# A change to a kernel

A Trainium2 kernel in raw Bass. Each change is traced through the code before it is run; then its result is given, and at the end why.

## The inputs

From the reference program:

~~~python
D_MODEL = 1024
BATCH = 1
SEQ = 512
DEPTH = 2
EPS = 1e-6
HEAD_DIM = 64
Q_BLOCK = 128
LRU_WIDTH = 512
LRU_BLOCKS = 8
LRU_BLOCK = LRU_WIDTH // LRU_BLOCKS
CONV_WIDTH = 4
LRU_C = 8.0
NSA_HEADS = 8
NSA_KV_GROUPS = 2
NSA_HPG = NSA_HEADS // NSA_KV_GROUPS
CMP_LEN = 32
CMP_STRIDE = 16
CMP_HIDDEN = 128
SLC_LEN = 64
SLC_TOPN = 8
WIN = 512
FORCE_SCORE = 1e4
DSA_HEADS = 16
DSA_KV_HEADS = 2
DSA_HPG = DSA_HEADS // DSA_KV_HEADS
IDX_HEADS = 8
IDX_DIM = 64
IDX_TOPK_MAX = 256
D_FF = -(-8 * D_MODEL // (3 * 256)) * 256
NSA_Q = NSA_HEADS * HEAD_DIM
NSA_KV = NSA_KV_GROUPS * HEAD_DIM
IN0_SIZES = (LRU_WIDTH, LRU_WIDTH, NSA_Q, NSA_KV, NSA_KV, NSA_KV, NSA_KV, NSA_KV, NSA_KV, NSA_HEADS * 3)
IN0 = sum(IN0_SIZES)
MIX0 = LRU_WIDTH + NSA_Q
IN1_SIZES = (DSA_HEADS * HEAD_DIM, DSA_KV_HEADS * HEAD_DIM, DSA_KV_HEADS * HEAD_DIM, IDX_HEADS * IDX_DIM, IDX_DIM, IDX_HEADS)
IN1 = sum(IN1_SIZES)
MIX1 = DSA_HEADS * HEAD_DIM
A_WIDTH = D_MODEL // 2
CHUNK = 128
BLOCK = 128
def setup_inputs(seed=0):
    out = dict(first_inputs(seed))
    for name, value in second_inputs(seed + 1).items():
        if name != "x":
            out[name + "_2"] = value
    return out
def setup_inputs(seed=0):
    import zlib
    import numpy as np
    out = dict(_drawn_inputs(seed))
    spreads = {}
    factors = {'l0_norm_mix': 3.32,
     'l0_norm_ffn': 2.95,
     'l0_mod_b': 2.993,
     'l0_conv_b': 4.936,
     'l0_lru_ba': 8.0,
     'l0_lru_bx': 8.0,
     'l0_cmp_pe_k': 7.447,
     'l0_cmp_w1_k': 2.783,
     'l0_cmp_w2_k': 2.684,
     'l1_norm_mix': 3.877,
     'l1_norm_ffn': 2.92,
     'l1_mod_b': 4.042,
     'even_norm_g_2': 3.423,
     'even_b_in_2': 3.221,
     'even_v_ln_g_2': 8.0,
     'even_v_ln_b_2': 8.0,
     'even_b_s_2': 6.364,
     'even_conv_b_2': 3.26,
     'even_conv_ln_g_2': 16.002,
     'even_conv_ln_b_2': 16.433,
     'odd_norm_g_2': 8.0,
     'ffn_norm_g_2': 3.054,
     'ffn_conv_b_2': 3.133,
     'final_norm_g_2': 8.092}
    for name, (base, spread) in spreads.items():
        noise = np.random.default_rng([zlib.crc32(name.encode()), seed]).standard_normal(out[name].shape)
        drawn = base * np.exp(spread * noise) if base else spread * noise
        out[name] = jnp.asarray(drawn.astype(out[name].dtype))
    for name, factor in factors.items():
        out[name] = (out[name] * factor).astype(out[name].dtype)
    return out
~~~

## The kernel

This version passes the check below. Parts that the changes do not touch are left out, as marked.

~~~python
from contextlib import ExitStack
import numpy as np
import concourse.bass as bass
from concourse import mybir
F32 = mybir.dt.float32
F32R = mybir.dt.float32r
ALU = mybir.AluOpType
ACT = mybir.ActivationFunctionType
AX_X = mybir.AxisListType.X
P = 128
D = 1024
T = 512
KB = D // P
# ... lines 14 to 26 left out
IDX_HEADS = 8
TAPS_LRU, TAPS_CONV, TAPS_FFN = 4, 31, 3
RING = 4
# ... lines 30 to 37 left out
P_Q0 = P_AX + LC
P_AGATE = P_Q0 + 4
P_KS, P_KW, P_VS, P_VW = range(P_AGATE + LC, P_AGATE + LC + 4)
P_OUT0 = P_VW + 1
P_FFN0 = P_OUT0 + KB
# ... lines 43 to 51 stand in the diff
P_U = P_V2 + 4
P_OUT2 = P_U + 4
P_TAP = P_AG + 4
TAPS_WITH = {P_TAP + _n: taps for _n, taps in enumerate((2, 2, 2, 2, 2, 4, 2, 4, 4, 2))}
POOL_TAPS = sum(TAPS_WITH.values())
# ... lines 57 to 65 left out
assert all(p % 2 == 0 for p in (P_VS, P_V1, P_V2, P_V3))
# ... lines 67 to 75 left out
PAIR_AT = {}
for _p in range(MOD_UNTIL):
    if _p % 2 or _p in (P_AGATE, P_OUT0, P_OUT0 + 2):
        PAIR_AT[_p] = len(PAIR_AT)
assert len(PAIR_AT) == PAIRS and P_FFN0 % 2 == 0
# ... lines 81 to 87 stand in the diff
AT_ATTENTION = MOD_FIRST + 2 * (PAIR_AT[P_OUT0 - 1] + 1)
COLS = {}
_at = 0
for _name, _n in [
    ("c", KB), ("g0mix", KB), ("g0ffn", KB), ("g1mix", KB), ("g1ffn", KB), ("modb", 2 * MOD),
# ... lines 93 to 96 left out
]:
    COLS[_name] = _at
    _at += _n
N_COLS = _at
def build(nc, A):
    with ExitStack() as ctx:
# ... lines 103 to 112 left out
        bank = [ctx.enter_context(nc.psum_tensor(f"bank{n}", [P, 512], F32)) for n in range(8)]
# ... lines 114 to 118 left out
        h_hi = sb("h_hi", [P, KB, T], F32R)
        h_lo = sb("h_lo", [P, KB, T], F32R)
# ... lines 121 to 124 left out
        assert place[0] == mx
# ... lines 126 to 155 left out
        assert place[0] <= nc.sbuf_usable_end
# ... lines 157 to 197 left out
        q1 = g("q1", [P, KB, T], 0)
        qi = g("qi", [P, 4, T], 16)
        kiT = g("kiT", [P, T], 24)
        k1 = sb("k1", [P, T], at=mx)
# ... lines 202 to 243 left out
        panel_done = sem("panel_done")
        bank_free = sem("bank_free")
# ... lines 246 to 311 left out
        relu_ready = sem("relu_ready")
# ... lines 313 to 339 left out
        def taps_beside(p):
            start = 1 + sum(n for q, n in TAPS_WITH.items() if q < p)
# ... lines 342 to 355 left out
        ADD_AT = [SQ_AT[r] - KB * (r > 0) - sum(q < r for q in LAST_BY_PE) for r in range(12)]
        FOLDED = (5, 7, 8, 9)
        first, second = (h_hi, h_lo), (g_hi, g_lo)
# ... lines 359 to 382 left out
        assert len(PAIRS0) == N_PAIR
        def rows_of(b):
            return slice(HD * b, HD * b + HD)
        def q_of(run, pair, b):
            i, c, _ = pair
            return (q0, q1, q3)[run][rows_of(b), c, P * i:P * i + P]
        def k_of(run, pair, b):
# ... lines 390 to 393 left out
            return k1[rows_of(b), 0:n] if run == 1 else k3[rows_of(b), c, 0:n]
# ... lines 395 to 397 left out
        def v_of(run, pair, b, j):
            _, c, br = pair
            if run == 0:
                return vtok0[:, j, P * (br - 1) + HD * b:P * (br - 1) + HD * b + HD]
            if run == 1:
# ... lines 403 to 411 stand in the diff
        FIRST_OUT = (4, 0, 0)
        def group_of(run, n):
            return n // GROUP[run]
        def group_ended(run, n):
            return n >= 0 and n % GROUP[run] == GROUP[run] - 1
        def blocks_of(run, n, of):
            i = PAIRS1[n][0]
            both = sorted(TURNS[0] if i in TURNS[0] else TURNS[1])
            assert both[0] == min(PAIRS0[n][0], PAIRS0[n ^ 1][0])
# ... lines 421 to 428 left out
        def out_block(run, n, of):
            k = FIRST_OUT[run] + (PAIRS0, PAIRS1, PAIRS1)[run][n][1]
            return blocks_of(run, n, of[:, k, :].rearrange("p (i t) -> p i t", i=QB))
        def out_landed(run, k):
# ... lines 433 to 439 stand in the diff
            fixed = max(EARLY[run], 1)
            return bank[4 + b] if n < fixed else bank[own[(2 * (n - fixed) + b) % len(own)]]
        @block.sync
        def _(sp_):
# ... lines 444 to 448 left out
            def load_pair(m, after):
                sp_.wait_ge(mod_summed, after)
                sp_.dma_start(modraw[:, :, :], A["pairs"][m]).then_inc(mod_landed, 16)
# ... lines 452 to 461 left out
            sp_.dma_start(modraw[:, :, :], A["pairs"][0]).then_inc(mod_landed, 16)
# ... lines 463 to 480 left out
        def _(pool):
# ... lines 482 to 492 left out
            def weights(run, n):
                at = N_PAIR * run + n
                w, u = P * ((PAIRS0, PAIRS1, PAIRS1)[run][n][0] + 1), 2 * at % 64
                both = prob[:, PROB_SLOT[n % PROB_STEPS], :, 0:w]
                pool.wait_ge(factor_ready, at + 1)
                pool.tensor_tensor(both, both, stat[:, 2, u:u + 2].rearrange("p (b o) -> p b o", o=1)
                                   .broadcast_to((P, 2, w)), ALU.mult).then_inc(weights_ready, 1)
            def attention(run):
                for n in range(EARLY[run], N_PAIR):
                    weights(run, n)
                    if run == 0 and n in (8, 9, 10, 11):
                        recurrence_low(n - 8)
            def recurrence_low(c):
                pool.wait_ge(y_hi, c + 1)
                of = (2, 3, 0, 1)[c]
                pool.tensor_tensor(h_lo[:, of, :], ya[:, of, :], h_hi[:, of, :].bitcast(F32), ALU.subtract).then_inc(y_lo, 1)
            for n in range(KB // 2):
                pool.wait_ge(squares_ready, 2 * n + 2)
                pool.tensor_tensor(sq0[:, 2 * n, :], sq0[:, 2 * n, :], sq0[:, 2 * n + 1, :], ALU.add).then_inc(two_added, 1)
            split_from(0, P_OUT0 + 2)
            weights(0, 0)
            split_from(P_OUT0 + 2, 2)
# ... lines 515 to 524 stand in the diff
                        pool.tensor_tensor(score, irel[:, n % 4, 0:P * (i + 1)],
                                           mask[:, i, 0:P * (i + 1)] if hh == 0 else score, ALU.add).then_inc(idx_pool_added, 1)
            attention(1)
            split_from(P_OUT1 + RING, P_AG - P_OUT1 - RING)
            pool.wait_ge(layer2_landed, 48)
# ... lines 530 to 539 left out
            weights(2, 0)
            weights(2, 1)
            split_from(P_OUT3 + 2, 2)
            attention(2)
            split_from(P_OUT3 + RING, N_PANELS - P_OUT3 - RING)
        @block.tensor
        def _(pe):
# ... lines 547 to 568 left out
            def by_k(p, m_hi, m_lo, ready, ks):
                for k in ks:
                    pe.wait_ge(h_lo_ready, ready + k + 1)
                    for slot in range(p % RING, p % RING + 3):
                        if k == 0:
                            pe.wait_ge(lo_ready, p + slot - p % RING + 1)
                            if p >= RING:
                                pe.wait_ge(bank_free, p + slot - p % RING - RING + 1)
# ... lines 577 to 579 left out
                        if k == KB - 1:
                            m.then_inc(panel_done, 1)
            def panel(p, slot, m_hi, m_lo, nk=KB, moving=None):
                pe.wait_ge(lo_ready, p + 1)
                if not isinstance(p, int) or p >= RING:
                    pe.wait_ge(bank_free, p - RING + 1)
                for k in range(nk):
                    if moving is not None:
                        pe.wait_ge(moving[0], moving[1] + k + 1)
                    wh, wl = w_hi[:, slot, P * k:P * k + P], w_lo[:, slot, P * k:P * k + P]
                    m = three(bank[slot][:, :], wh, wl, m_hi[:, k, :], m_lo[:, k, :], k == 0, k == nk - 1)
                m.then_inc(panel_done, 1)
            def token_panels(p, beside=None):
                pe.wait_ge(lo_ready, p + 2)
                pe.wait_ge(bank_free, p - RING + 2)
                slot = p % RING
                m_hi, m_lo = second if p >= P_V3 else first
                for j in range(QB):
# ... lines 598 to 602 left out
                    if j == QB - 1:
                        m.then_inc(panel_done, 2)
                    if beside is not None:
                        beside(j)
            def panels(p0, n, m_hi, m_lo, nk=KB, moving=None, mods=False):
                with pe.Fori(0, n // 4) as it:
                    for j in range(4):
                        panel(it * 4 + (p0 + j), (p0 + j) % RING, m_hi, m_lo, nk, moving if j == 0 else None)
# ... lines 611 to 614 left out
                for p in range(p0 + n // 4 * 4, p0 + n):
                    panel(p, p % RING, m_hi, m_lo, nk)
                    if mods:
                        with_mods(p)
            def two_first(p, m_hi, m_lo, size, f):
                for ks in (range(size - 1), range(size - 1, size)):
                    for q in (p, p + 1):
                        at = q % RING
                        if ks[0] == 0:
                            pe.wait_ge(lo_ready, q + 1)
                            pe.wait_ge(bank_free, q - RING + 1)
# ... lines 626 to 629 left out
                        if ks[0]:
                            m.then_inc(panel_done, 1)
# ... lines 632 to 664 left out
            def ffn(layer, p0, r):
                f, p = FC * layer, p0
                up, down = UP_FROM[layer], DOWN_FROM[layer]
                for n, size in enumerate(PARTS):
                    begun = 0
                    if n == 0 and r in FOLDED:
                        panel(p, p % RING, *up, moving=(h_lo_ready, KB * H_OF[r]))
                        column_sums(r)
                        panel(p + 1, (p + 1) % RING, *up)
                        spread(r, bank[5], QB)
                        begun = 2
                    elif n == 0:
                        by_k(p, *up, KB * H_OF[r], range(KB))
                        panel(p + 3, (p + 3) % RING, *up)
# ... lines 679 to 689 left out
                    f += size
            def attention(run, p_out, last_panels=None):
                pairs_, at = (PAIRS0, PAIRS1, PAIRS1)[run], N_PAIR * run
                def scores(n):
# ... lines 694 to 699 stand in the diff
                        pe.wait_ge(masked_ready, 2 * (at + n) + 2 - len(SCORE_BANKS[run]))
                    w = P * (pairs_[n][0] + 1)
                    for b in range(2):
                        pe.matmul(score_bank(run, n, b)[:, 0:w], q_of(run, pairs_[n], b), k_of(run, pairs_[n], b),
# ... lines 704 to 731 left out
                def out_part(p, ks):
                    slot, (m_hi, m_lo) = p % RING, OUT_IN[run]
                    if ks[0] == 0:
                        pe.wait_ge(lo_ready, p + 1)
                        pe.wait_ge(bank_free, p - RING + 1)
# ... lines 737 to 741 left out
                    if ks[-1] == KB - 1:
                        m.then_inc(panel_done, 1)
                if last_panels is not None:
                    last_panels(lambda j: scores(j // 2) if j in range(0, 2 * EARLY[run], 2) else None)
                for n in range(EARLY[run], SCORES_AHEAD):
                    scores(n)
                for n in range(N_PAIR):
                    if n + SCORES_AHEAD < N_PAIR:
                        scores(n + SCORES_AHEAD)
# ... lines 751 to 772 left out
            by_k(0, h_hi, h_lo, 0, (0, 1, 2, 3))
            first_batch(2)
            first_batch(3)
            by_k(0, h_hi, h_lo, 0, (4, 5, 6, 7))
# ... lines 777 to 793 left out
            def gate_products():
                pe.wait_ge(gate_split, 2)
                for k in range(KB):
                    m = three(bank[5][0:24, :], wg_hi[:, k, :], wg_lo[:, k, :], h_hi[:, k, :], h_lo[:, k, :],
# ... lines 798 to 826 left out
            for p in range(3, P_VS):
                panel(p, p % RING, h_hi, h_lo)
# ... lines 829 to 835 left out
                elif p == 5:
                    pe.wait_ge(lsig_ready, 2)
                    gate_products()
                elif p == 6:
                    pe.wait_ge(gate_sig, 1)
                    hidden(1)
                elif p == 7:
                    pe.wait_ge(hid_ready, 2)
                    lru_gates(1)
                elif p == 8:
                    pe.wait_ge(lsig_ready, 4)
                    hidden_and_gates_turned()
                elif p == 9:
                    pe.wait_ge(hid_copied, 1)
                    second_layer()
                elif p == 10:
                    pe.wait_ge(cmp_ready, 1)
                    pe.wait_ge(bank_free, P_AGATE)
                    compressed_scores()
                elif p == 11:
                    pe.wait_ge(cs_added, 1)
                    lru_gates(2)
                elif p == 12:
                    pe.wait_ge(lsig_ready, 6)
                    lru_gates(3)
                elif p == 14:
# ... lines 862 to 864 left out
            def last_panels(beside):
                token_panels(P_VS, beside)
                with_mods(P_VS)
                with_mods(P_VW)
                pe.wait_ge(bank_free, P_OUT0)
            attention(0, P_OUT0, last_panels)
            for p in range(P_OUT0 + 2, P_OUT0 + KB):
                panel(p, p % RING, h_hi, h_lo)
                with_mods(p)
            rstd(1)
            ffn(0, P_FFN0, 1)
            rstd(2)
            by_k(P_QI, h_hi, h_lo, KB * H_OF[2], range(KB))
# ... lines 878 to 884 stand in the diff
                    pe.wait_ge(relu_ready, 2 * m - 2)
                for b in range(2):
                    rows_ = slice(HD * b, HD * b + HD)
                    pe.matmul(bank[4 + 2 * (m % 2) + b][:, 0:P * (i + 1)], qi[rows_, c, P * i:P * i + P],
# ... lines 889 to 900 stand in the diff
            for k_range in (range(KB - 1), range(KB - 1, KB)):
                for p in (P_AG, P_AG + 1):
                    slot = p % RING
                    if k_range[0] == 0:
                        pe.wait_ge(lo_ready, p + 1)
                        pe.wait_ge(bank_free, p - RING + 1)
                    for k in k_range:
                        pe.wait_ge(h_lo_ready, KB * H_OF[5] + k + 1)
                        m = three(bank[slot][:, :], w_hi[:, slot, P * k:P * k + P], w_lo[:, slot, P * k:P * k + P],
                                  h_hi[:, k, :], h_lo[:, k, :], k == 0, k == KB - 1)
                    if k_range[0]:
                        m.then_inc(panel_done, 1)
            column_sums_twice()
            def k_blocks(p, ks, ready):
                slot = p % RING
                if ks[0] == 0:
                    pe.wait_ge(lo_ready, p + 1)
                    pe.wait_ge(bank_free, p - RING + 1)
                for k in ks:
                    if ready:
                        pe.wait_ge(y_lo, LC + k + 1)
                    m = three(bank[slot][:, :], w_hi[:, slot, P * k:P * k + P], w_lo[:, slot, P * k:P * k + P],
                              h_hi[:, k, :], h_lo[:, k, :], k == 0, k == KB - 1)
                    if k == KB - 1:
                        m.then_inc(panel_done, 1)
# ... lines 926 to 929 left out
            panels(P_AG + 3, 5, h_hi, h_lo)
            def taps_of_chunk3(ks):
                pe.wait_ge(diag_ready, 1)
                pe.wait_ge(rb4_ready, 1)
                pe.wait_ge(bank_free, P_V2)
# ... lines 935 to 949 left out
            for p in range(P_U, P_OUT2):
                panel(p, p % RING, h_hi, h_lo)
# ... lines 952 to 954 left out
            for c in range(4):
                pe.wait_ge(bank_free, P_U + c + 1)
# ... lines 957 to 985 left out
            panels(P_OUT2 + 4, KB - 4, h_hi, h_lo)
            ffn(2, P_FFN2, 7)
            for p in range(P_Q3, P_V3):
                panel(p, p % RING, g_hi, g_lo, moving=(h_lo_ready, KB * H_OF[8]) if p == P_Q3 else None)
                if p == P_Q3:
                    column_sums(8)
                elif p == P_Q3 + 1:
# ... lines 993 to 996 left out
            def last_panels(beside):
                token_panels(P_OUT3 - 2, beside)
                pe.wait_ge(bank_free, P_OUT3)
            pe.wait_ge(rot_done, 2 * KB)
            attention(2, P_OUT3, last_panels)
# ... lines 1002 to 1005 left out
        def _(act):
            def split_hi(p, slot=None, landed=None):
                if isinstance(p, int):
                    if p >= N_PANELS:
                        return
                    slot, landed = p % RING, 16 * (p // RING + 1)
                act.wait_ge(raw_landed[slot], landed)
                if not isinstance(p, int) or p >= RING:
                    act.wait_ge(panel_done, p - RING + 1)
                act.activation(w_hi[:, slot, :], raw[:, slot, :], ACT.Copy).then_inc(hi_ready, 1)
            def split_hi_loop(it, p):
                split_hi(it * 4 + p, p % RING, it * 16 + 16 * (p // RING + 1))
# ... lines 1018 to 1021 left out
            def take_root(r, width=D):
                of = bank[4][:, 0:QB]
                if r in LAST_BY_PE:
                    act.wait_ge(eight_ready, LAST_BY_PE.index(r) + 1)
# ... lines 1026 to 1029 left out
            def h_high(r):
                for k in range(KB):
                    if r == 0 and k == 4:
                        split_hi(3)
                    act.wait_ge(t_ready, KB * H_OF[r] + k + 1)
                    act.activation(h_hi[:, k, :], tn[:, k % 2, :], ACT.Identity, bias=shift(r, k)).then_inc(h_hi_ready, 1)
            def project(p0, r):
                for n in range(KB):
                    if n < KB - 1:
                        split_hi(p0 + n + RING)
                    act.wait_ge(bank_free, p0 + n + 1)
                    square(r, n, x[:, n, :])
                split_hi(p0 + KB - 1 + RING)
            def project_folded(p0, r):
                for n in range(KB):
                    act.wait_ge(bank_free, p0 + n + 1)
                    act.activation(FOLD_IN[r][0][:, n, :], x[:, n, :], ACT.Copy, scale=gain(r, n)).then_inc(h_hi_ready, 1)
# ... lines 1047 to 1051 left out
                    split_hi(p0 + n + RING)
            def ffn(layer, p0, r):
                f, p = FC * layer, p0
                for part, size in enumerate(PARTS):
                    with act.Fori(0, size // 2) as it:
                        for a in range(2):
                            slot = (p + 2 * a) % RING
                            if layer < 2:
                                act.wait_ge(panel_done, it * 4 + (p + 2 * a + 1))
# ... lines 1061 to 1067 left out
                            act.activation(DOWN_FROM[layer][0][:, it * 2 + a, :], prod[:, a, :], ACT.Copy).then_inc(f_hi_ready, 1)
# ... lines 1069 to 1075 left out
                    elif layer in (0, 3):
# ... lines 1077 to 1080 left out
            def exponentials(run, n):
                w = P * ((PAIRS0, PAIRS1, PAIRS1)[run][n][0] + 1)
                for b in range(2):
                    u = 2 * (N_PAIR * run + n) + b
                    row = row_of(n, b, w)
                    act.wait_ge(masked_ready, u + 1)
                    act.activation(row, row, ACT.Exp, bias=stat[:, 0, u % 64:u % 64 + 1], scale=-1.0,
                                   accum_out=stat[:, 1, u % 64:u % 64 + 1]).then_inc(exp_ready, 1)
            def attention(run):
                pairs_, at = (PAIRS0, PAIRS1, PAIRS1)[run], N_PAIR * run
                def copy_even(n):
                    act.wait_ge(pt_done, 2 * (at + n) + 1)
                    if n >= 2:
                        act.wait_ge(pv_done, at + n - 1)
                    w = P * (pairs_[n][0] + 1)
                    act.activation(probT[:, 2 * (n % 2), 0:w], bank[2][:, 0:w], ACT.Copy).then_inc(pt_even, 1)
                    if odd_by_scalar(run, n):
                        act.wait_ge(pt_done, 2 * (at + n) + 2)
                        act.activation(probT[:, 2 * (n % 2) + 1, 0:w], bank[3][:, 0:w], ACT.Copy).then_inc(pt_odd, 1)
                def recurrence_high(c):
                    act.wait_ge(y_ready, c + 1)
                    of = (2, 3, 0, 1)[c]
                    act.activation(h_hi[:, of, :], ya[:, of, :], ACT.Copy).then_inc(y_hi, 1)
                def out_high(n):
                    act.wait_ge(pv_done, at + n + 1)
                    act.activation(out_block(run, n, OUT_IN[run][0]),
                                   group_bank(run, n)[:, 0:2 * P].rearrange("p (i t) -> p i t", i=2), ACT.Copy)\
                        .then_inc(ot_hi, 1)
                for n in range(N_PAIR):
                    if n >= SCORES_AHEAD:
                        copy_even(n - SCORES_AHEAD)
                    if n >= EARLY[run]:
                        exponentials(run, n)
                    if run == 0 and n in (5, 6, 7, 8):
                        recurrence_high(n - 5)
                    if group_ended(run, n - SCORES_AHEAD - 1):
                        out_high(n - SCORES_AHEAD - 1)
                for n in range(N_PAIR - SCORES_AHEAD, N_PAIR):
                    copy_even(n)
                    if group_ended(run, n - 1):
                        out_high(n - 1)
                out_high(N_PAIR - 1)
# ... lines 1123 to 1130 left out
            for p in range(3):
                split_hi(p)
# ... lines 1133 to 1144 left out
            def copy_out(p):
                act.wait_ge(panel_done, p + 1)
                if p == P_Q0:
                    act.wait_ge(bank_free, P_Q0)
                if p < P_AGATE:
                    out = q0[:, p - P_Q0, :]
                elif p < P_KS:
# ... lines 1152 to 1154 left out
                act.activation(out, bank[p % RING][:, :], ACT.Copy).then_inc(bank_free, 1)
# ... lines 1156 to 1175 left out
            for p in range(P_OUT0):
                if p == 2:
                    act.wait_ge(small_landed, 16)
                    act.activation(wg_hi[:, :, :], w_small[:, :, :], ACT.Copy).then_inc(gate_split, 1)
                elif p == 4:
                    hidden_gelu(0)
                elif p == 5:
                    lru_sigmoids(0)
                elif p == 6:
                    act.wait_ge(gate_done, 1)
                    act.activation(gT[0:24, :], bank[5][0:24, :], ACT.Sigmoid).then_inc(gate_sig, 1)
                elif p == 7:
                    hidden_gelu(1)
                    act.dma_start(mask[:, :, :], A["causal"]).then_inc(masks_landed, 16)
                elif p == 8:
                    lru_sigmoids(1)
                elif p == 9:
                    lru_decays((0, 1))
                elif p == 12:
# ... lines 1195 to 1197 left out
                elif p == 13:
                    lru_sigmoids(3)
                elif p == 15:
                    act.wait_ge(cpt_done, 1)
                    for half in range(2):
                        act.activation(cpT[:, half, :, :], bank[4 + half][:, :].rearrange("p (i t) -> p i t", i=QB), ACT.Copy)\
                            .then_inc(cpt_copied, 1)
                    lru_decays((2, 3))
                elif p == 16:
                    act.wait_ge(bank_free, P_AGATE + LC)
# ... lines 1208 to 1211 left out
                if p == P_VS:
                    exponentials(0, 0)
                split_hi(p + RING)
            act.wait_ge(panel_done, P_OUT0)
            attention(0)
            project(P_OUT0, 1)
            take_root(1)
            h_high(1)
# ... lines 1220 to 1226 stand in the diff
                row = irel[:, n % 4, 0:P * (i + 1)]
                act.wait_ge(idx_done, n + 1)
                if 4 <= n < IDX_HEADS + 4:
                    act.wait_ge(idx_added, n - 3)
                elif n >= 4:
                    act.wait_ge(idx_pool_added, n - IDX_HEADS - 3)
                act.activation(row, bank[4 + n % 4][:, 0:P * (i + 1)], ACT.Relu, scale=IDX_SCALE).then_inc(relu_ready, 1)
# ... lines 1234 to 1248 stand in the diff
            act.dma_start(bs[:, :, :], A["bs"]).then_inc(layer2_landed, 16)
            project(P_OUT1, 3)
            take_root(3)
            h_high(3)
# ... lines 1253 to 1258 left out
            act.activation(rb4[:, :], bank[5][:, :], ACT.Copy).then_inc(rb4_ready, 1)
            def make_taps(p):
                for k in taps_beside(p):
# ... lines 1262 to 1265 left out
                    act.activation(tapped[:, k % 2, :], pad[:, 1, k:k + T], ACT.Copy, scale=col("cconv", 4 * k + 1))\
                        .then_inc(tap_made, 1)
            for c in range(4):
                split_hi(P_AG + 2 * c + RING)
                make_taps(P_AG + 2 * c)
                p = P_AG + 2 * c + 1
                act.wait_ge(panel_done, p + 1)
                if c >= 2:
                    act.wait_ge(bank_free, p - 3)
                act.wait_ge(gate_scaled, c + 1)
                act.activation(sg[:, c % 2, :], bank[p % RING][:, :], ACT.Sigmoid, bias=col("bgg", c)).then_inc(sg_ready, 1)
                split_hi(p + RING)
                make_taps(p)
                if c == 1:
                    for k in range(PE_TAPS):
                        m = act.activation(diag(k), ident[:, :], ACT.Copy, scale=col("cconv", 4 * k + 3))
                    m.then_inc(diag_ready, 1)
            for p in range(P_V2, P_U):
                split_hi(p + RING)
                if p < P_U - 1:
                    make_taps(p)
            act.wait_ge(bank_free, P_U)
# ... lines 1288 to 1291 left out
            act.activation(cout[:, 3, :], bank[PE_TAP_BANK][:, :], ACT.Copy).then_inc(chunk3_ready, 1)
            make_taps(P_U - 1)
            for c in range(4):
                split_hi(P_U + c + RING)
                make_taps(P_U + c)
            for c in range(4):
                act.wait_ge(bank_free, P_U + c + 1)
                act.activation(u2[:, c, :], u2[:, c, :], ACT.Gelu_apprx_tanh, bias=col("bu", c)).then_inc(u_ready, 1)
            for c in range(4):
                act.wait_ge(y_ready, LC + c + 1)
                act.activation(h_hi[:, c, :], ysp[:, c % 2, :], ACT.Copy).then_inc(y_hi, 1)
# ... lines 1303 to 1309 left out
            for c in range(4):
                act.wait_ge(cn_ready, c + 1)
                act.activation(h_hi[:, 4 + c, :], ysp[:, c % 2, :], ACT.Silu, bias=col("clnb", c))
# ... lines 1313 to 1318 left out
            for p in range(P_Q3, P_V3):
                n = p - P_Q3
                act.wait_ge(panel_done, p + 1)
# ... lines 1322 to 1325 left out
                for half in range(4):
                    of = half ^ 1
                    m = act.activation(rot[32 * half:32 * half + 32, n % 2, :], bank[p % RING][32 * of:32 * of + 32, :],
                                       ACT.Copy)
# ... lines 1330 to 1332 left out
                split_hi(p + RING)
            for p in range(P_V3, P_OUT3):
                if p == P_OUT3 - 2:
                    exponentials(2, 0)
                    exponentials(2, 1)
                split_hi(p + RING)
            attention(2)
# ... lines 1340 to 1348 left out
        def _(dve):
            MUL, ADD, SUB = ALU.mult, ALU.add, ALU.subtract
            def panel_ready(p):
                dve.wait_ge(panel_done, p + 1)
            def copy_out(p, out):
                panel_ready(p)
                dve.tensor_copy(out, bank[p % RING][:, :]).then_inc(bank_free, 1)
            def tokens_of(p, half):
                return bank[p % RING + half][:, :].rearrange("p (j n) -> p j n", j=2)
            def copy_tokens(p, out, at, times=None):
                panel_ready(p + 1)
                for half in range(2):
                    to = out[:, 2 * half:2 * half + 2, at:at + 2 * P]
                    if times is None:
                        dve.tensor_copy(to, tokens_of(p, half)).then_inc(bank_free, 1)
                    else:
                        each = times[:, 2 * half:2 * half + 2].rearrange("p (j o) -> p j o", o=1)
                        dve.tensor_tensor(to, tokens_of(p, half), each.broadcast_to((P, 2, 2 * P)), MUL)\
                            .then_inc(bank_free, 1)
# ... lines 1368 to 1381 left out
            def rstd(r):
                if r not in LAST_BY_PE:
                    acc_done()
                else:
                    dve.wait_ge(seven_ready, LAST_BY_PE.index(r) + 1)
# ... lines 1387 to 1406 left out
            def norm_h(r, after_rstd=None):
# ... lines 1408 to 1411 left out
                def low(k):
                    dve.wait_ge(h_hi_ready, at + k + 1)
                    dve.scalar_tensor_tensor(out=h_lo[:, k, :], in0=tn[:, k % 2, :], scalar=shift(r, k),
                                             in1=h_hi[:, k, :].bitcast(F32), op0=ADD, op1=SUB).then_inc(h_lo_ready, 1)
# ... lines 1416 to 1425 left out
            def add_x(p, n, scale_by):
                panel_ready(p)
                dve.scalar_tensor_tensor(out=x[:, n, :], in0=bank[p % RING][:, :], scalar=scale_by, in1=x[:, n, :],
                                         op0=MUL, op1=ADD).then_inc(bank_free, 1)
# ... lines 1430 to 1460 left out
            def conv3(layer, it, p, tap, out, n_col):
                name, slot = ("fw2", "fb2") if layer == 2 else ("fw3", "fb3"), p % RING
                dve.wait_ge(panel_done, it * 4 + (p + 1))
# ... lines 1464 to 1477 left out
            def ffn(layer, p0, r):
# ... lines 1479 to 1484 left out
                for part, size in enumerate(PARTS):
                    dve.drain()
                    with dve.Fori(0, size // 2) as it:
                        for a in range(2):
                            pg, pu = p + 2 * a, p + 2 * a + 1
                            if layer < 2:
                                dve.wait_ge(silu_ready, it * 2 + (f + a + 1))
                                dve.wait_ge(panel_done, it * 4 + (pu + 1))
# ... lines 1493 to 1495 left out
                                dve.sem_inc(bank_free, 2)
                            else:
                                n_col = it * 2 + (f - FC * layer + a)
                                conv3(layer, it, pg, 0, cgate[:, a, :], n_col).then_inc(bank_free, 1)
                                dve.drain()
                                dve.sem_inc(cgate_ready, 1)
                                conv3(layer, it, pu, 1, cval[:, :], n_col).then_inc(bank_free, 1)
# ... lines 1503 to 1519 left out
                    elif layer in (0, 3):
# ... lines 1521 to 1524 left out
            def masked(run, n, b):
                i, u = (PAIRS0, PAIRS1, PAIRS1)[run][n][0], 2 * (N_PAIR * run + n) + b
                w = P * (i + 1)
                dve.wait_ge(score_ready, u + 1)
                if n >= PROB_STEPS:
                    dve.wait_ge(pt_done, u - b - 2 * PROB_STEPS + 2)
                dve.tensor_tensor_reduce(row_of(n, b, w), score_bank(run, n, b)[:, 0:w], mask[:, i, 0:w],
                                         -SCALE, HIGHEST, ADD, ALU.min, stat[:, 0, u % 64:u % 64 + 1])\
                    .then_inc(masked_ready, 1)
            def invert(run, n):
                at = N_PAIR * run + n
                u = 2 * at % 64
                dve.wait_ge(exp_ready, 2 * at + 2)
                factor = stat[:, 2, u:u + 2]
                m = dve.reciprocal(factor, stat[:, 1, u:u + 2])
                if run == 0:
                    i, c, br = PAIRS0[n]
                    gate = small[:, i, :].rearrange("p (b c n) -> p c n b", b=2, n=3)[:, c, br, :]
                    dve.drain()
                    m = dve.tensor_tensor(factor, factor, gate, MUL)
                m.then_inc(factor_ready, 1)
            def attention(run, beside=None, times=0):
                pairs_, at = (PAIRS0, PAIRS1, PAIRS1)[run], N_PAIR * run
                half = N_PAIR // 2 - 1
                def copy_odd(n):
                    dve.wait_ge(pt_done, 2 * (at + n) + 2)
                    if n >= 2:
                        dve.wait_ge(pv_done, at + n - 1)
                    w = P * (pairs_[n][0] + 1)
                    dve.tensor_copy(probT[:, 2 * (n % 2) + 1, 0:w], bank[3][:, 0:w]).then_inc(pt_odd, 1)
                def out_low(n):
                    dve.wait_ge(ot_hi, OT_AT[run] + group_of(run, n) + 1)
                    to_hi, to_lo = OUT_IN[run]
                    dve.tensor_tensor(out_block(run, n, to_lo),
                                      group_bank(run, n)[:, 0:2 * P].rearrange("p (i t) -> p i t", i=2),
                                      out_block(run, n, to_hi).bitcast(F32), SUB).then_inc(ot_lo, 1)
                early = EARLY[run]
                for n in range(N_PAIR):
                    if n >= early:
                        masked(run, n, 0)
                    if n >= SCORES_AHEAD and not odd_by_scalar(run, n - SCORES_AHEAD):
                        copy_odd(n - SCORES_AHEAD)
                    if n >= early:
                        masked(run, n, 1)
                    if n > early:
                        invert(run, n - 1)
                    if group_ended(run, n - SCORES_AHEAD - 2):
                        out_low(n - SCORES_AHEAD - 2)
                    if run == 0 and n in (0, 1):
                        recurrence_gated(n)
                    if run == 0 and n in STEP_AT:
                        beside(STEP_AT.index(n))
                    elif run == 1 and n < half:
                        for _ in range((n + 1) * times // half - n * times // half):
                            beside()
                invert(run, N_PAIR - 1)
                for n in range(N_PAIR - SCORES_AHEAD, N_PAIR):
                    if not odd_by_scalar(run, n):
                        copy_odd(n)
                    if group_ended(run, n - 2):
                        out_low(n - 2)
                out_low(N_PAIR - 1)
                dve.drain()
# ... lines 1588 to 1677 left out
            def first_h(n):
# ... lines 1679 to 1692 left out
                for k in (2 * n, 2 * n + 1):
                    dve.wait_ge(h_hi_ready, k + 1)
                    dve.scalar_tensor_tensor(out=h_lo[:, k, :], in0=tn[:, k % 2, :], scalar=shift(0, k),
                                             in1=h_hi[:, k, :].bitcast(F32), op0=ADD, op1=SUB).then_inc(h_lo_ready, 1)
# ... lines 1697 to 1733 left out
            def lay_blocks(kv):
                dve.wait_ge(panel_done, kv + 1)
# ... lines 1736 to 1796 left out
            for p in range(P_OUT0):
                if p in (P_KC, P_VC):
# ... lines 1799 to 1802 left out
                    dve.sem_inc(bank_free, 1)
                elif p == 2:
                    dve.wait_ge(gate_split, 1)
                    dve.tensor_tensor(wg_lo[:, :, :], w_small[:, :, :], wg_hi[:, :, :].bitcast(F32), SUB).then_inc(gate_split, 1)
                elif p == 9:
                    turned_copies()
                elif p == 10:
                    diagonals()
                elif p == 11:
                    compressed_max()
                elif p == 13:
# ... lines 1814 to 1819 left out
                elif p == P_VW:
                    invert(0, 0)
                    dve.wait_ge(bank_free, P_VS)
# ... lines 1823 to 1826 left out
                elif p == 10:
                    lru_scan(0)
                elif p == 12:
                    lru_scan(1)
                elif p == 16:
                    dve.wait_ge(masks_landed, 16)
                    masked(0, 0, 0)
                    masked(0, 0, 1)
# ... lines 1835 to 1839 left out
            attention(0, sum_in_steps)
# ... lines 1841 to 1850 left out
            for p in range(P_QI, P_V1):
                copy_out(p, qi[:, p - P_QI, :])
            panel_ready(P_V1 + 1)
            for half in range(2):
                both = tokens_of(P_V1, half)
                dve.tensor_copy(small[:, 2 * half:2 * half + 2, 0:IDX_HEADS], both[:, :, P:P + IDX_HEADS])
                dve.tensor_copy(v1t[:, 2 * half:2 * half + 2, :], both[:, :, 0:P]).then_inc(bank_free, 1)
            copy_out(P_KI, kiT[:, :])
            dve.drain()
            for n in range(IDX_HEADS):
                i, hh = QB - 1, n
                w = P * (i + 1)
                score = iacc[:, i - 1, 0:w]
                dve.wait_ge(relu_ready, n + 1)
                dve.drain()
                dve.scalar_tensor_tensor(out=score, in0=irel[:, n % 4, 0:w], scalar=small[:, i, hh:hh + 1],
                                         in1=mask[:, i, 0:w] if hh == 0 else score, op0=MUL, op1=ADD)\
# ... lines 1868 to 1870 left out
            def pick():
                i, n = picks.pop(0)
                if n == 0 and i < QB - 1:
                    dve.wait_ge(idx_pool_added, IDX_HEADS * (QB - 1 - i))
                score, best = iacc[:, i - 1, 0:P * (i + 1)], top8[:, n % 3, :]
                dve.max(best, score)
                dve.drain()
                dve.match_replace(out=score, in_to_replace=best, in_values=score, imm_value=TAKEN)
                dve.drain()
                if n == TOPK // 8 - 1:
# ... lines 1881 to 1886 stand in the diff
            norm_h(3)
            ffn(1, P_FFN1, 3)
            rstd_twice()
            dve.tensor_copy(rb[:, :], bank[6][:, :])
            both_inverse = root[:, 5 * QB:6 * QB]
# ... lines 1892 to 1899 left out
            def conv_taps(n, chunks):
                for _n in range(n):
# ... lines 1902 to 1927 left out
            for c in range(4):
# ... lines 1929 to 1938 left out
                dve.sem_inc(bank_free, 2)
# ... lines 1940 to 1943 left out
            for p in (P_V2, P_V2 + 2):
                at = P * (p - P_V2)
                panel_ready(p + 1)
                for j in range(QB):
# ... lines 1948 to 1950 left out
                    if j % 2:
                        m.then_inc(bank_free, 1)
# ... lines 1953 to 1976 left out
            for c in range(4):
                panel_ready(P_U + c)
                dve.tensor_tensor(u2[:, c, :], bank[(P_U + c) % RING][:, :], rb[:, :], MUL).then_inc(bank_free, 1)
                if c < 3:
                    conv_taps(4, (0, 2, 3))
            def mix_low(c):
                dve.wait_ge(y_hi, LC + c + 1)
                dve.tensor_tensor(h_lo[:, c, :], ysp[:, c % 2, :], h_hi[:, c, :].bitcast(F32), SUB).then_inc(y_lo, 1)
# ... lines 1985 to 2007 left out
            assert tuple(done) == DONE_ORDER, done
# ... lines 2009 to 2018 left out
            def conv_low(c):
                dve.wait_ge(y_hi, LC + 4 + c + 1)
                dve.tensor_tensor(h_lo[:, 4 + c, :], ysp[:, c % 2, :], h_hi[:, 4 + c, :].bitcast(F32), SUB)\
# ... lines 2022 to 2046 left out
            for p in range(P_Q3, P_V3):
# ... lines 2048 to 2050 left out
                dve.tensor_tensor(out, bank[p % RING][:, :], rope[:, 0, :], MUL).then_inc(bank_free, 1)
# ... lines 2052 to 2057 left out
            for p in range(P_V3 + 2, P_OUT3, 2):
                if p == P_OUT3 - 2:
                    for n in range(EARLY[2]):
                        for b in range(2):
                            masked(2, n, b)
                    invert(2, 0)
                    invert(2, 1)
                copy_tokens(p, v3t, P * (p - P_V3), root[:, QB:2 * QB])
            attention(2)
# ... lines 2067 to 2072 left out
def panel_arrays(w):
    kb, nb = w.shape[0] // P, w.shape[1] // P
    out = np.zeros((nb, P, KB, P), np.float32)
    out[:, :, 0:kb] = w.reshape(kb, P, nb, P).transpose(2, 1, 0, 3)
    return out.reshape(nb, P, KB * P)
def pairs(w, n_pairs):
    return np.ascontiguousarray(w.reshape(w.shape[0], 2, n_pairs, HD).transpose(0, 2, 1, 3).reshape(w.shape[0], -1))
def rows_by_pairs(w, n_pairs):
    return pairs(w.T, n_pairs).T
def ffn_panels(wg, wu, wd):
    g, u, out, at = panel_arrays(wg), panel_arrays(wu), [], 0
    for size in PARTS:
        both = np.stack([g[at:at + size], u[at:at + size]], axis=1).reshape(2 * size, P, KB * P)
        out += [both, panel_arrays(wd[P * at:P * (at + size)])]
        at += size
    return out
def laid_out(a):
# ... lines 2090 to 2092 left out
    parts = [panel_arrays(w[:, n[k]:n[k] + P]) for k in ("kc", "vc")]
    parts += [panel_arrays(w[:, 512:1024]), panel_arrays(pairs(w[:, 1024:1536], 4)), panel_arrays(w[:, 0:512])]
    parts += [panel_arrays(w[:, n[k]:n[k] + P]) for k in ("ks", "kw", "vs", "vw")]
    w = f["l0_w_out"]
    parts += [panel_arrays(np.concatenate([w[0:LRU], rows_by_pairs(w[LRU:], 4)]))]
    parts += ffn_panels(f["l0_ffn_wg"], f["l0_ffn_wu"], f["l0_ffn_wd"])
    w = f["l1_w_in"]
    ki = w[:, 1792:1856]
    index_weights = np.zeros((D, P), np.float32)
# ... lines 2102 to 2108 stand in the diff
    parts += [np.stack([za[8:12], za[12:16]], axis=1).reshape(8, P, KB * P), za[4:8], za[0:4],
              panel_arrays(f["even_w_out_2"][0])]
    up, down = f["ffn_w_up_2"], f["ffn_w_down_2"]
    parts += ffn_panels(up[0][:, 0:FF], up[0][:, FF:], down[0])
    parts += [panel_arrays(f["odd_w_qkv_2"][0]), panel_arrays(f["odd_w_o_2"][0])]
    parts += ffn_panels(up[1][:, 0:FF], up[1][:, FF:], down[1])
    out = {"panels": np.concatenate(parts)}
    assert out["panels"].shape[0] == N_PANELS
    mods = np.concatenate([panel_arrays(f["l0_mod_w"]), panel_arrays(f["l1_mod_w"])])
    out["first"] = np.stack([mods[[2 * n, 2 * n + 1, KB + 2 * n, KB + 2 * n + 1]] for n in range(BATCHES)]).transpose(0, 2, 1, 3)
    out["pairs"] = mods[MOD_FIRST:].reshape(PAIRS, 2, P, KB * P).transpose(0, 2, 1, 3)
# ... lines 2120 to 2135 left out
    assert out["cols"].shape == (P, N_COLS)
# ... lines 2137 to 2185 left out
~~~

## The check

Each version is built for the chip and then run in the instruction-level simulator with its race detector on. The run must end, and the outputs must be finite and agree with the reference within bounds. A version can fail by a data race, a semaphore race, a deadlock, NaN or inf, wrong values, a read of memory that it has not written, or a refusal by the build. The simulator fills memory that was never written with NaN and refuses most reads of bytes that still belong to an earlier tile.

## Change 1, to the kernel above

~~~diff
--- before.py
+++ after.py
@@ -43,9 +43,9 @@
 P_QI = P_FFN0 + FFN_PANELS
 P_V1 = P_QI + 4
 P_KI = P_V1 + 2
-P_Q1 = P_KI + 1
-P_K1 = P_Q1 + KB
-P_OUT1 = P_K1 + 1
+P_K1 = P_KI + 1
+P_Q1 = P_K1 + 1
+P_OUT1 = P_Q1 + KB
 P_FFN1 = P_OUT1 + KB
 P_AG = P_FFN1 + FFN_PANELS
 P_V2 = P_AG + 8
@@ -81,7 +81,9 @@
 IN_ATTENTION = (P_OUT0, P_OUT0 + 1, P_OUT0 + 2)
 PROB_STEPS = 4
 SCORES_AHEAD = 3
-PICKED_FIRST = 33
+PICKED_FIRST = 32
+MASKED_AT = (24, 27)
+INDEX_BEHIND = (2, 1, 2, 1, 2)
 STEP_AT = (*range(4, 12), *range(14, 22), *range(24, 32))
 def sum_slot(m):
     return 4 if m == PAIR_AT[IN_ATTENTION[2]] else 2 * (m % 2)
@@ -403,9 +405,12 @@
                 return v1t[:, j, HD * b:HD * b + HD]
             at = HD * place_of(pair, b)
             return v3t[:, j, at:at + HD]
-        EARLY = (1, 0, 2)
+        EARLY = (1, 2, 2)
         INDEX = [(i, c) for i in reversed(range(1, QB)) for c in range(IDX_HEADS // 2)]
         FIRST_INDEX = IDX_HEADS // 2
+        INDEX_AFTER = [range(FIRST_INDEX + sum(INDEX_BEHIND[:q]), FIRST_INDEX + sum(INDEX_BEHIND[:q + 1]))
+                       for q in range(KB)]
+        assert INDEX_AFTER[-1].stop == len(INDEX)
         GROUP = (4, 2, 2)
         GROUPS = [N_PAIR // size for size in GROUP]
         OT_AT = [sum(GROUPS[:run]) for run in range(3)]
@@ -433,7 +438,7 @@
             return OT_AT[run] + GROUPS[run] // 2 + k - FIRST_OUT[run] + 1
         def odd_by_scalar(run, n):
             return run == 0 and n % 2 == 0 or run == 1 and n < N_PAIR // 2
-        SCORE_BANKS = ((0, 1, 6), (0, 1, 6, 7), (6, 7, 0, 1))
+        SCORE_BANKS = ((0, 1, 6), (6, 7, 0, 1), (6, 7, 0, 1))
         PROB_SLOT = (0, 2, 3, 1)
         def score_bank(run, n, b):
             own = SCORE_BANKS[run]
@@ -515,10 +520,12 @@
             attention(0)
             split_from(P_OUT0 + RING, P_Q1 - P_OUT0)
             for p in range(P_Q1, P_OUT1):
+                if p + RING >= P_OUT1 + 2:
+                    weights(1, p + RING - P_OUT1 - 2)
                 split_lo(p + RING, (p + RING) % RING)
-                for n in (2 * (p - P_Q1), 2 * (p - P_Q1) + 1):
-                    if n < 2 * len(INDEX) - IDX_HEADS:
-                        i, hh = INDEX[(n + IDX_HEADS) // 2][0], n % IDX_HEADS
+                for m in INDEX_AFTER[p - P_Q1]:
+                    for n in (2 * m - IDX_HEADS, 2 * m - IDX_HEADS + 1):
+                        i, hh = INDEX[m][0], n % IDX_HEADS
                         score = iacc[:, i - 1, 0:P * (i + 1)]
                         pool.wait_ge(idx_scaled, n + 1)
                         pool.drain()
@@ -694,6 +701,11 @@
                     if run == 0 and n == 0:
                         pe.wait_ge(bank_free, P_VS)
                         pe.wait_ge(cpt_copied, 2)
+                    if run == 1 and n == 0:
+                        pe.wait_ge(relu_ready, 2 * len(INDEX))
+                        pe.wait_ge(bank_free, P_Q1 + 1)
+                    if run == 1 and n == SCORES_AHEAD:
+                        pe.wait_ge(bank_free, P_OUT1)
                     if 0 < n < EARLY[run]:
                         pe.wait_ge(masked_ready, 2 * at + 2 * n)
                     elif n > max(EARLY[run], 1):
@@ -878,7 +890,8 @@
             panel(P_QI + 3, (P_QI + 3) % RING, h_hi, h_lo)
             token_panels(P_V1)
             panel(P_KI, P_KI % RING, h_hi, h_lo)
-            pe.wait_ge(bank_free, P_Q1)
+            panel(P_K1, P_K1 % RING, h_hi, h_lo)
+            pe.wait_ge(bank_free, P_K1)
             def index_scores(m):
                 i, c = INDEX[m]
                 if m >= 2:
@@ -889,12 +902,16 @@
                               kiT[rows_, 0:P * (i + 1)], start=True, stop=True).then_inc(idx_done, 1)
             for m in range(FIRST_INDEX):
                 index_scores(m)
-            for p in range(P_Q1, P_OUT1):
+            for p in range(P_Q1, P_OUT1 - 2):
                 panel(p, p % RING, h_hi, h_lo)
-                if FIRST_INDEX + p - P_Q1 < len(INDEX):
-                    index_scores(FIRST_INDEX + p - P_Q1)
-            pe.wait_ge(bank_free, P_OUT1)
-            attention(1, P_OUT1)
+                for m in INDEX_AFTER[p - P_Q1]:
+                    index_scores(m)
+            def last_panels(beside):
+                beside(0)
+                panel(P_OUT1 - 2, (P_OUT1 - 2) % RING, h_hi, h_lo)
+                beside(2)
+                panel(P_OUT1 - 1, (P_OUT1 - 1) % RING, h_hi, h_lo)
+            attention(1, P_OUT1, last_panels)
             panels(P_OUT1 + 2, KB - 2, h_hi, h_lo)
             rstd(3)
             ffn(1, P_FFN1, 3)
@@ -1220,7 +1237,7 @@
             ffn(0, P_FFN0, 1)
             take_root(2)
             h_high(2)
-            for p in range(P_QI, P_Q1):
+            for p in range(P_QI, P_K1):
                 split_hi(p + RING)
             def index_relu(n):
                 i, hh = INDEX[n // 2][0], n % IDX_HEADS
@@ -1234,15 +1251,21 @@
                 if n >= IDX_HEADS:
                     act.drain()
                     act.activation(row, row, ACT.Copy, scale=small[:, i, hh:hh + 1]).then_inc(idx_scaled, 1)
+            act.wait_ge(panel_done, P_K1 + 1)
+            act.wait_ge(bank_free, P_K1)
+            act.activation(k1[:, :], bank[P_K1 % RING][:, :], ACT.Copy).then_inc(bank_free, 1)
+            split_hi(P_K1 + RING)
             for n in range(IDX_HEADS):
                 index_relu(n)
             for p in range(P_Q1, P_OUT1):
                 act.wait_ge(panel_done, p + 1)
-                act.activation(q1[:, p - P_Q1, :] if p < P_K1 else k1[:, :], bank[p % RING][:, :], ACT.Copy).then_inc(bank_free, 1)
+                act.activation(q1[:, p - P_Q1, :], bank[p % RING][:, :], ACT.Copy).then_inc(bank_free, 1)
                 split_hi(p + RING)
-                for n in (IDX_HEADS + 2 * (p - P_Q1), IDX_HEADS + 2 * (p - P_Q1) + 1):
-                    if n < 2 * len(INDEX):
-                        index_relu(n)
+                for m in INDEX_AFTER[p - P_Q1]:
+                    index_relu(2 * m)
+                    index_relu(2 * m + 1)
+                if p in (P_OUT1 - 3, P_OUT1 - 2):
+                    exponentials(1, p - P_OUT1 + 3)
             attention(1)
             act.dma_start(wsT[:, :, :], A["wsT"]).then_inc(layer2_landed, 16)
             act.dma_start(rows[:, :, :], A["rows"]).then_inc(layer2_landed, 16)
@@ -1881,6 +1904,12 @@
                     dve.tensor_scalar(mask[:, i, 0:P * (i + 1)], score, TAKEN / 1.5, NEG, ALU.is_gt, MUL)
             for _n in range(PICKED_FIRST):
                 pick()
+                if _n in MASKED_AT:
+                    dve.drain()
+                    for b in range(2):
+                        masked(1, MASKED_AT.index(_n), b)
+                elif _n - 2 in MASKED_AT:
+                    invert(1, MASKED_AT.index(_n - 2))
             dve.drain()
             attention(1, pick if picks else None, len(picks))
             project(1, P_OUT1, 3)
@@ -2102,7 +2131,7 @@
     index_weights[:, 0:IDX_HEADS] = w[:, 1856:1864]
     parts += [panel_arrays(w[:, 1280:1792]), panel_arrays(w[:, 1152:1280]), panel_arrays(index_weights),
               panel_arrays(np.concatenate([ki, ki], axis=1)),
-              panel_arrays(pairs(w[:, 0:1024], KB)), panel_arrays(w[:, 1024:1152]), panel_arrays(rows_by_pairs(f["l1_w_out"], KB))]
+              panel_arrays(w[:, 1024:1152]), panel_arrays(pairs(w[:, 0:1024], KB)), panel_arrays(rows_by_pairs(f["l1_w_out"], KB))]
     parts += ffn_panels(f["l1_ffn_wg"], f["l1_ffn_wu"], f["l1_ffn_wd"])
     w = f["even_w_in_2"][0]
     za = panel_arrays(w)
~~~

### Trace

1. Hunks in order.
- Panel order: `P_K1 = P_KI + 1`, `P_Q1 = P_K1 + 1`, `P_OUT1 = P_Q1 + KB`.
- Constants `PICKED_FIRST = 32`, `MASKED_AT`, `INDEX_BEHIND`.
- `EARLY[1]` 0 to 2; `INDEX_AFTER` added.
- `SCORE_BANKS[1]` becomes (6, 7, 0, 1).
- Pool: `weights(1, ·)` among the last splits; adds follow `INDEX_AFTER`.
- PE: new waits in `scores` on relu_ready and bank_free.
- PE: k1 panel before the index scores; the last two q1 panels move into `last_panels`.
- Scalar: k1 copied first, relus regrouped, two early exponentials.
- Vector: early `masked` and `invert` among the picks.
- Host: k1's panel ahead of q1's.

2. Panel numbering. The sum P_KI + 1 + KB + 1 is unchanged, so `P_OUT1` does not move. The host list now reads 1280:1792 (QI), 1152:1280 and index weights (V1), ki twice (KI), 1024:1152 (K1), then `pairs(w[:, 0:1024], KB)` (Q1). This matches the constants. Pool's `split_from(P_OUT0 + RING, P_Q1 - P_OUT0)` ends at P_Q1 + 3 and the loop begins at p + RING = P_Q1 + 4. No panel is skipped or split twice.

3. Slots. The assert makes P_V1 even and P_OUT1 = P_V1 + 12, so P_OUT1 has P_V1's slot, 2 or 0. With P_FFN0 = P_OUT0 + 8 and the pattern of P_OUT0 = 18 (KC, VC, four AX, four Q0, four gate, four more), an FFN of a multiple of four panels gives slot 2. The q1 panels then take 2,3,0,1,2,3,0,1, and the last two take banks 0 and 1. The exact FFN count is left out.

4. The k1 copy. PE runs `panel(P_K1, ...)`, which waits bank_free P_K1 - 3, so its bank's previous panel is freed. Scalar waits panel_done P_K1 + 1 and then `bank_free, P_K1`, which only Vector's copies up to KI can meet; it then increments. Could Scalar's increment stand in for Vector's in PE's `pe.wait_ge(bank_free, P_K1)`? The scalar increment comes only after the count has reached P_K1, so no.

5. k1's bytes, at mx, are now written before the relus. Could irel, q1 or iacc overwrite them? In the old order k1 was written while Pool could still be adding irel rows (relu 23 waits only idx_pool_added 12), while iacc was still being picked and q1 was live. Overlap with any of those would have been an unordered access or damage in the checked version. qi and kiT sit in the g area at 16 and 24, beside q1 at 0. The placement lines themselves are left out.

6. `INDEX_AFTER`: the list has 12 entries and FIRST_INDEX is 4. The ranges are 4..5, 6, 7..8, 9, 10..11, then three empty ones. The assert holds at 12. PE covers q = 0..5, which includes every entry. Scalar and Pool run the same ranges.

7. Index buffers by hand. m = 4 gives relus 8 and 9. Relu 8 waits idx_added 5 and writes irel slot 0; its Pool add is n = 0, slot 0. Relu 12 waits idx_pool_added 1, the add that frees slot 0. The last, relu 23, waits 12. Pool reaches n = 15 at q = 4. PE's m waits relu_ready 2m - 2: with two index scores back to back (m = 10, 11), m = 11 waits 20, which Scalar reaches at m = 9. No cycle appears.

8. Score banks in run 1. `fixed` is 2: n = 0, 1 use banks 4, 5; n = 2 uses 6, 7; n = 3 uses 0, 1; n = 4 uses 6, 7. Index scores used banks 4..7, and n = 0 waits relu_ready 24, after every one was read. n = 1 waits masked_ready 2at + 2. n = 2 has no masked wait and needs none. n = 3 waits `bank_free, P_OUT1`, so q1's last banks 0 and 1 are empty, and masked_ready 2at + 4. n = 4 waits 2at + 6, which is n = 2 masked. Banks 2 and 3 for transposes follow the same bank_free wait.

9. q1 readiness. n = 0 waits bank_free P_Q1 + 1: k1 and q1 chunk 0. Groups of two share a chunk, so n = 1 reads chunk 0 also. n = 2 comes after panel P_OUT1 - 1, which waited bank_free P_OUT1 - 4 = P_Q1 + 4, chunks 0..3. n = 3 onward has all. `out_landed` counts chunks in ascending order, so chunk 1 at n = 2 fits; `PAIRS1` is left out.

10. Could the early work deadlock? Scalar at P_OUT1 - 3 copies, splits, then waits masked n = 0. PE issues scores(0) after that panel; its relu wait was met by Scalar at q = 4. Vector reaches pick 24 needing idx_pool_added 8, already supplied by Pool. Scalar then copies P_OUT1 - 2, and scores(1) follows that panel. Vector inverts n = 0 at pick 26 with exp_ready 2at + 2, masks n = 1 at 27, inverts at 29. Pool first waits factor_ready here before splitting P_OUT1 + 2, while panel P_OUT1 - 1 was split at p = P_OUT1 - 5. The chain always goes forward.

11. Counts into the main loops. Scalar and Vector skip n < 2; Vector's next invert is at n = 3, for n = 2; Pool's `range(EARLY[run], N_PAIR)` starts at 2. Nothing is done twice. `PROB_SLOT` 0 and 2 are last used in run 0, closed long before.

12. Is the mask complete at picks 24 and 27? The old 33 with `half` = 15 (N_PAIR 32) fits 48 picks, 16 per block, one per step. Block 3's mask would be written at pick 15, block 2's at 31, block 1's in the loop. n = 0, 1 are the two blocks of one turn. With turns (0, 3) and (1, 2) only causal block 0 and finished block 3 are read, and the added `dve.drain()` orders the write. With (2, 3) block 2 would be unfinished and values wrong. `TURNS` is left out; the sorted and `min` handling fits either.

13. Remaining picks: 16 over 15 steps, `(n + 1) * 16 // 15` sums to 16 by n = 14. Block 1's mask is done before n = 16.

14. Does prob share bytes with irel? The old masked(1, 0) followed pick 32's wait for idx_pool_added 16; the new one follows only 8. If the bytes overlapped, Pool's last reads would be unordered with Vector's write. Placement lines are left out and no printed line shows an overlap.

15. Weighing: every printed semaphore and bank count closes. The riskiest new access is the mask read at pick 27; for a finished block it is closed by the picks' order and `dve.drain()`. Second is prob written before the last index adds. Neither shows a fault in the printed lines, so the forecast is a pass, with wrong values or a data race as the alternatives.

Verdict before the run: it passes the check (chance of passing: 77 in 100).

### Result

The version passed the check. It also gave the right result on a Trainium2 chip.

## Why change 1 passed

A near version failed with a semaphore race:

~~~text
SemaphoreRace: Activation (I-11901) increments semaphore 124:bank_free from 101 to 102 and is not ordered after PE (I-4026)'s wait for it >= 101, which can be met by DVE (I-15711) (incremented it to 99), DVE (I-15713) (incremented it to 100), DVE (I-15715) (incremented it to 101) and also by DVE (I-15711) (incremented it to 99), DVE (I-15713) (incremented it to 100) and this update: on hardware the wait may pass after either.
~~~

From that version to this one:

~~~diff
--- before.py
+++ after.py
@@ -1253,4 +1253,5 @@
                     act.activation(row, row, ACT.Copy, scale=small[:, i, hh:hh + 1]).then_inc(idx_scaled, 1)
             act.wait_ge(panel_done, P_K1 + 1)
+            act.wait_ge(bank_free, P_K1)
             act.activation(k1[:, :], bank[P_K1 % RING][:, :], ACT.Copy).then_inc(bank_free, 1)
             split_hi(P_K1 + RING)
~~~

The weak place is the count of `bank_free`, which Vector and Scalar both raise. In the old order Scalar's first copy waited for a panel that PE ran after its own wait `pe.wait_ge(bank_free, P_Q1)`, so that increment could not meet the wait. Change 1 puts `panel(P_K1, ...)` before `pe.wait_ge(bank_free, P_K1)`, and panel_done alone no longer gives that order.

`act.wait_ge(bank_free, P_K1)` restores it: Scalar adds its one only after Vector's copies up to `copy_out(P_KI, kiT[:, :])` have counted.

The near version lacks only this line. Its message has DVE raising the count to 99, 100 and 101, and Activation to 102. That fits P_K1 = 101: two `v1t` copies, the `kiT` copy, then k1. PE's wait for 101 is likely the one before `index_scores`; the message does not name the line, and the panel at P_Q1 + 2 waits for the same value. Without the line, 99, 100 and Scalar's increment could meet it, and PE could read `kiT` before its copy (not run on a chip). The message states the rule: a wait must not be one that different increments can meet.

The trace in hindsight. The forecast was right. Step 4 decided it: it asked whether Scalar's increment could stand in for Vector's and closed that with the line that the near version lacks. It did not give the old kernel's protection, PE's wait standing before the first panel that Scalar copied.

One count in step 14 is too low. The new masked(1, 0) does not follow only 8 Pool adds: it waits for the scores of n = 0, PE issues those after relu_ready 24, and relu 23 waited for idx_pool_added 12. Adds 13 to 16 are still not covered by that chain, so the step's question about shared bytes stands. These recounts agree: relu_ready 24, ranges ending at 12, banks 6, 7 then 0, 1, and masked waits 2at + 4 and 2at + 6.

Steps 3, 5, 9, 12 and 14 leaned on left-out lines or guesses (panel count, placement, `PAIRS1`, `TURNS`). The message's counts fit slot 2 for P_OUT1 = 110. The pass, with the chip's right result, settles the doubts over k1's bytes, prob against irel, and an unfinished mask at pick 27.

To carry over. When a reorder puts a panel copied by a second engine before a wait on a counter that both engines raise, check that the second engine's increment cannot come before the first engine's last counted one.
